# A change to a kernel

A Trainium2 kernel in raw Bass. Each change is traced through the code before it is run; then its result is given, and at the end why.

## The inputs

From the reference program:

~~~python
D_MODEL = 1024
BATCH = 1
SEQ = 256
DEPTH = 2
N_A_LAYERS = DEPTH // 2
N_B_LAYERS = DEPTH - N_A_LAYERS
RMS_EPS = 1e-6
RET_HEADS = D_MODEL // 256
RET_QK_DIM = D_MODEL // RET_HEADS
RET_V_DIM = 2 * D_MODEL // RET_HEADS
RET_IN_WIDTH = 6 * D_MODEL
RET_CHUNK = 128
RET_ROT_BASE = 10000.0
GN_EPS = 1e-6
ATT_HEADS = 16
ATT_HEAD_DIM = D_MODEL // ATT_HEADS
DIL_GROUPS = ((128, 1), (512, 4), (2048, 16))
N_GROUPS = 3
ATT_BLOCK = 128
ROPE_THETA = 500000.0
ROPE_DIMS = ATT_HEAD_DIM // 4
Q_WIDTH = N_GROUPS * ATT_HEADS * ATT_HEAD_DIM
D_FF = 2816
CONV_WIDTH = 3
MEM_LEN = 256
EPS = 1e-6
GLA_HEADS = 4
GLA_DV = 96
GLA_DK = 48
GLA_QK = GLA_HEADS * GLA_DK
GLA_WIDTH = GLA_HEADS * GLA_DV
GLA_GATE_RANK = 16
GLA_TAU = 16.0
GLA_CHUNK = 64
CONV_WIDTH_2 = 256
CONV_K = 3
MLA_HEADS = 6
MLA_NOPE = 64
MLA_ROPE = 32
MLA_V = 64
MLA_Q_RANK = 256
MLA_KV_RANK = 256
MLA_WIDTH = MLA_HEADS * MLA_V
ROPE_BASE = 10000.0
Q_BLOCK = 128
D_MIX = GLA_WIDTH + CONV_WIDTH_2 + MLA_WIDTH
def setup_inputs(seed=0):
    out = dict(first_inputs(seed))
    for name, value in second_inputs(seed + 1).items():
        if name != "x":
            out[name + "_2"] = value
    return out
def setup_inputs(seed=0):
    import zlib
    import numpy as np
    out = dict(_drawn_inputs(seed))
    spreads = {}
    factors = {'kv_norm': 3.264,
     'norm_ffn_post': 2.89,
     'ffn_conv_b': 2.833,
     'norm_mix_2': 4.492,
     'gla_b_gate_2': 44.078,
     'gla_norm_2': 64.0,
     'mla_q_norm_2': 8.0,
     'mla_kv_norm_2': 8.0,
     'norm_xattn_2': 29.041,
     'norm_mem_2': 27.652,
     'norm_final_2': 7.945}
    for name, (base, spread) in spreads.items():
        noise = np.random.default_rng([zlib.crc32(name.encode()), seed]).standard_normal(out[name].shape)
        drawn = base * np.exp(spread * noise) if base else spread * noise
        out[name] = __import__('jax').numpy.asarray(drawn.astype(out[name].dtype))
    for name, factor in factors.items():
        out[name] = (out[name] * factor).astype(out[name].dtype)
    return out
~~~

## The kernel

This version passes the check below. Parts that the changes do not touch are left out, as marked.

~~~python
from contextlib import ExitStack
import numpy as np
import concourse.bass as bass
from concourse import mybir
ALU = mybir.AluOpType
ACT = mybir.ActivationFunctionType
F32 = mybir.dt.float32
F32R = mybir.dt.float32r
I32 = mybir.dt.int32
AX_X = mybir.AxisListType.X
P = 128
SEQ = 256
NT = SEQ // P
D = 1024
KD = D // P
DEPTH = 2
RET_HEADS, RET_QK, RET_V = 4, 256, 512
RET_KT = RET_HEADS * RET_V // P
ATT_HEADS, ATT_HD, GROUPS = 16, 64, ((128, 1), (512, 4), (2048, 16))
# ... lines 20 to 22 left out
ORDER = (0, 2, 1)
PLACES = ((0, 0), (0, 1), (1, 1), (0, 2), (1, 2), (1, 0))
assert all(d == 1 or d % NT == 0 for w, d in GROUPS)
DIL_KEYS = tuple(SEQ if d == 1 else P for w, d in GROUPS)
DIL_W = sum(DIL_KEYS)
PW = 2 * NG * ATT_HD
ITEMS = 2 * NG
D_FF = 2816
# ... lines 31 to 34 left out
GLA_H, GLA_DK, GLA_DV, GLA_C, GLA_RANK, GLA_TAU = 4, 48, 96, 64, 16, 16.0
GQK, GV = GLA_H * GLA_DK, GLA_H * GLA_DV
NCHUNK = SEQ // GLA_C
CONV = 256
MLA_H, NOPE, MROPE, MV = 6, 64, 32, 64
MQK = NOPE + MROPE
MLA_W = MLA_H * MV
RANK = 256
# ... lines 43 to 49 left out
CUT = np.cumsum((0,) + SPLITS)
CW = 2048
# ... lines 52 to 58 stand in the diff
    for h in range(RET_HEADS):
        blocks.append(("block", "ret_w_in", 0, np.concatenate([r(RET_QK) + h * RET_QK, r(RET_QK) + D + h * RET_QK]), r(KD)))
# ... lines 61 to 63 left out
    def ffn(layer):
        for i in range(FF_TILES):
            cols = np.concatenate([r(P) + i * P + half * D_FF for half in range(2)])
# ... lines 67 to 72 left out
    for b in range(PAIRS):
        cols = np.concatenate([r(ATT_HD) + g * gw + (2 * b + h) * ATT_HD for h, g in PLACES])
# ... lines 75 to 84 left out
        for cols in (part(9, 10), part(0, 1, 3), part(2)):
# ... lines 86 to 90 left out
        for cols in (part(11, 12), part(4), pairs(5, 7), pairs(6, 8)):
# ... lines 92 to 99 left out
    chunks, starts, at = [], [], 0
    for kind, name, layer, cols, ks in weight_blocks():
        step = 2 if kind == "out" else KD if len(cols) * KD == CW else 4
# ... lines 103 to 107 left out
COLS = {}
# ... lines 109 to 113 left out
    COLS[_name] = _at
    _at += _n
NCOLS = _at
# ... lines 117 to 120 left out
    ident = np.eye(P, dtype=f)
# ... lines 122 to 145 left out
    after = (same & (tok[:, None] > tok[None, :])).astype(f)
# ... lines 147 to 149 left out
def hybrid_stack(nc, x_in, wstream, cols_d, rows_in, gate_in, mem_in, pos_in, ident_d, ret_in, dil_in, sec_in, out):
    chunks, starts, _ = chunk_plan()
# ... lines 152 to 154 left out
    with ctx:
        def sb(name, shape, dt=F32):
            return ctx.enter_context(nc.sbuf_tensor(name, shape, dt))
        def sem(name):
            return ctx.enter_context(nc.semaphore(name))
        raw = sb("raw", [P, RAW, CW])
        whi = sb("whi", [P, RING, CW], F32R)
        wlo = sb("wlo", [P, RING, CW], F32R)
        x = sb("x", [P, NT, D])
        xn = sb("xn", [P, NT, D])
        ahl = sb("ahl", [P, KD, 2, SEQ], F32R)
        ahi, alo = ahl[:, :, 0, :], ahl[:, :, 1, :]
        bhi = sb("bhi", [P, 2 * KD, SEQ], F32R)
        blo = sb("blo", [P, 2 * KD, SEQ], F32R)
        ident = sb("ident", [P, P])
        cols = sb("cols", [P, NCOLS])
# ... lines 171 to 179 left out
        sq_sum, rstd, var_eps, half = stat[:, 0:8], stat[:, 8:16], stat[:, 16:24], stat[:, 24:32]
# ... lines 181 to 194 left out
        pair = ctx.enter_context(nc.psum_tensor("pair", [P, 2, 2, 512], F32))
        bank = ctx.enter_context(nc.psum_tensor("bank", [P, 4, 512], F32))
# ... lines 197 to 233 left out
        m_gqk, m_gv = cut(1600, NT, 400), cut(2400, NT, GV)
# ... lines 235 to 242 left out
        g_la, g_e, g_E1, g_E2, g_E3 = (cut(7776 + i * 384, NT, GQK) for i in range(5))
# ... lines 244 to 252 left out
        upto, after = tables[:, 384:512], tables[:, 512:640]
# ... lines 254 to 262 left out
        x_in_sem = [sem(f"x_in{t}") for t in range(NT)]
        ident_in, mix_gain_in, cols_in_sem, seeded = sem("ident_in"), sem("mix_gain_in"), sem("cols_in"), sem("seeded")
# ... lines 265 to 267 left out
        half_summed = sem("half_summed")
# ... lines 269 to 274 left out
        hi_ready, lo_ready, chunk_used = sem("hi_ready"), sem("lo_ready"), sem("chunk_used")
        drained_a = [sem(f"drained_by_act{i}") for i in range(2)]
        drained_v = [sem(f"drained_by_dve{i}") for i in range(2)]
        turned, turned_hi, turned_lo = sem("turned"), sem("turned_hi"), sem("turned_lo")
        ssq_ready, var_ready, rstd_ready = sem("ssq_ready"), sem("var_ready"), sem("rstd_ready")
# ... lines 280 to 285 stand in the diff
        rotated = sem("rotated")
# ... lines 287 to 304 left out
        o_split = sem("o_split")
# ... lines 306 to 313 left out
            def up(self, what, k=1):
                self.n[what] = self.n.get(what, 0) + k
                return self.n[what]
            def at(self, what):
                return self.n.get(what, 0)
# ... lines 319 to 340 left out
            return RET_HEADS + (l + 1) * MLA_H + l * MEM_H
# ... lines 342 to 355 stand in the diff
                    sp.wait_ge(lo_ready, ahead + (c - RAW + 1))
                src = wstream[bass.ds(offset + starts[c], P * width[c])].rearrange("(p n) -> p n", p=P)
                sp.dma_start(raw[:, c % RAW, 0:width[c]], src).then_inc(w_landed[c % RAW], 16)
            for c in range(len(FIRST_PARTS), RAW):
                load(c)
            sp.dma_start(cols[:, DEPTH * KD:], cols_d[:, DEPTH * KD:]).then_inc(cols_in_sem, 16)
            sp.dma_start(tables[:, :], ret_in).then_inc(ret_tables_in, 16)
            sp.dma_start(wgate[:, :], gate_in).then_inc(small_in, 16)
            sp.dma_start(posi[:, :], pos_in).then_inc(small_in, 16)
# ... lines 365 to 491 left out
        def _(pe):
            w = Walk()
            def product(out_ap, lhi, llo, rhi, rlo, first, last):
                pe.matmul(out_ap, lhi, rhi, start=first, stop=False, skip_group_check=True)
                pe.matmul(out_ap, lhi, rlo, start=False, stop=False, skip_group_check=True)
                return pe.matmul(out_ap, llo, rhi, start=False, stop=last, skip_group_check=True)
            def begin_block(reader):
                p, _, before = w.next_block(reader)
                if before["a"]:
                    pe.wait_ge(drained_a[p], before["a"])
                if before["v"]:
                    pe.wait_ge(drained_v[p], before["v"])
                return p
            def in_order(rows, t):
# ... lines 506 to 511 stand in the diff
                wd = len(cs)
                left = (KD if len(ks) == 4 else len(ks))
                k = 0
                between = list(between)
                while k < left:
                    c = w.chunk
                    pe.wait_ge(lo_ready, c + 1)
                    slot = c % RING
                    for s in range(len(ks)):
                        if lhs_ready is not None and s % 2 == 0:
                            lhs_ready(k, k + 2)
                        sl = slice(s * wd, (s + 1) * wd)
                        for t in range(NT):
                            mm = product(pair[:, p, t, 0:wd], tile(hi[:, k0 + k, :], t), tile(lo[:, k0 + k, :], t),
                                         whi[:, slot, sl], wlo[:, slot, sl], k == 0, k == left - 1)
                        k += 1
                        if s == len(ks) - 1:
                            mm.then_inc(chunk_used, 1)
                        if s % 2 and between:
                            between.pop(0)()
                    w.chunk += 1
            def features(reader, hi, lo, k0=0, lhs_ready=None, between=()):
                p = begin_block(reader)
                between = list(between)
                for k in range(0, KD, 4):
                    c = w.chunk
                    if c >= len(FIRST_PARTS):
                        pe.wait_ge(lo_ready, c + 1)
                    slot = c % RING
                    for s in range(4):
                        if c == 0 and s == 0:
                            accs = [pair[:, p, f // 2, (f % 2) * SEQ:(f % 2 + 1) * SEQ] for f in range(4)]
                            pe.wait_ge(part_hi, 1)
                            pe.wait_ge(turned_hi, 1)
                            for f in range(4):
                                pe.matmul(accs[f], whi[:, slot, f * P:(f + 1) * P], hi[:, k0, :], start=f % 2 == 0, stop=False, skip_group_check=True)
                            lhs_ready(0, 2)
                            for f in range(4):
                                pe.matmul(accs[f], whi[:, slot, f * P:(f + 1) * P], lo[:, k0, :], start=False, stop=False, skip_group_check=True)
# ... lines 551 to 556 stand in the diff
                        if lhs_ready is not None and s % 2 == 0:
                            lhs_ready(k + s, k + s + 2)
                        for f in range(4):
                            sl = slice(s * 512 + f * P, s * 512 + (f + 1) * P)
                            kk = k0 + k + s
                            mm = product(pair[:, p, f // 2, (f % 2) * SEQ:(f % 2 + 1) * SEQ],
                                         whi[:, slot, sl], wlo[:, slot, sl], hi[:, kk, :], lo[:, kk, :],
                                         k + s == 0 and f % 2 == 0, k + s == KD - 1)
                        if s == 3:
                            mm.then_inc(chunk_used, 1)
# ... lines 567 to 593 stand in the diff
                for k in range(KD):
                    both = ahl[:, k, :, :].rearrange("p c s -> p (c s)")
                    for f in range(2):
                        sl = slice((2 * k + f) * P, (2 * k + f + 1) * P)
# ... lines 598 to 602 left out
                    if k == KD - 1:
                        mm.then_inc(chunk_used, 1)
# ... lines 605 to 611 stand in the diff
                slot = c % RING
                if into is None:
# ... lines 614 to 620 stand in the diff
                    if second_free is not None and i == len(todo) // 2:
                        for free in second_free:
                            pe.wait_ge(*free)
                    if tile_ready is not None and nb == 0 and t == 0:
                        tile_ready(s)
                    k = tiles[s]
                    sl = slice(s * D + nb * 512, s * D + (nb + 1) * 512)
                    tk = slice(t * P, (t + 1) * P)
                    mm = product(into[t][:, nb, :], hi[:, k, tk], lo[:, k, tk], whi[:, slot, sl],
                                 wlo[:, slot, sl], first and s == 0, last and s == len(tiles) - 1)
                    if last and s == len(tiles) - 1 and i < len(todo) - 1:
# ... lines 632 to 638 stand in the diff
            def summed_in_pairs(second_free=None):
                into, sums_read[:] = [], []
                for t in range(NT):
                    if t and second_free is not None:
                        p, _, earlier = w.next_block("v")
                        second_free += [(reader[p], earlier[by]) for reader, by in ((drained_a, "a"), (drained_v, "v")) if earlier[by]]
# ... lines 645 to 647 left out
                    sums_read.append((drained_v[p], w.by[p]["v"]))
                return into
            def nothing():
                pass
            def turn(src, ks, dst):
                for i, k in enumerate(ks):
                    for t in range(NT):
# ... lines 655 to 663 stand in the diff
                elif k == 0 or t and k == 6:
# ... lines 665 to 670 left out
            def keep_warm(dst, n):
                for _ in range(n):
                    pe.transpose(dst, ident[:, :], ident[:, :])
            def next_pair():
                p = w.block % 2
                if w.by[p]["a"]:
                    pe.wait_ge(drained_a[p], w.by[p]["a"])
# ... lines 678 to 687 stand in the diff
                        mm = pe.transpose(bank[:, k // 2, (k % 2 * NT + t) * P:(k % 2 * NT + t + 1) * P],
                                          x[:, t, k * P:(k + 1) * P], ident[:, :])
# ... lines 690 to 698 stand in the diff
                    pe.wait_ge(mem_normed, NT * (l + 1))
# ... lines 700 to 706 left out
            def spread_rows():
# ... lines 708 to 712 left out
            def spread_phases():
# ... lines 714 to 716 left out
                for t in range(NT):
                    rows = slice(t * P // NT, (t + 1) * P // NT)
# ... lines 719 to 722 left out
            pe.wait_ge(seeded, 1)
# ... lines 724 to 731 stand in the diff
                if h:
                    pe.wait_ge(turned_lo, w.at("turn"))
# ... lines 734 to 748 left out
            def ret_turn(h):
                pe.wait_ge(z_ready, h + 1)
                turn(r_z, (0, 1), bank[:, 3, :])
                turn(r_z, (2, 3), bank[:, 0, :])
# ... lines 753 to 759 stand in the diff
                p = (w.block - 1) % 2
# ... lines 761 to 766 left out
            second_free = []
            into = summed_in_pairs(second_free)
            base = w.at("turn") - 2 * (RET_HEADS - 1)
            last = RET_HEADS - 1
            follow = {0: lambda: ret_scores(last), 1: lambda: ret_mix(last), 3: lambda: ret_turn(last)}
            for i in range(RET_KT // 2):
                pe.wait_ge(turned_lo, base + i + 1)
# ... lines 774 to 784 stand in the diff
                    if j:
                        i = j - 1
                        to_model(bhi, blo, (2 * (i % 4), 2 * (i % 4) + 1), i == 0, i == UPS - 1,
                                 tile_ready=lambda s: pe.wait_ge(gv_lo, base + 2 * i + s + 1))
# ... lines 789 to 825 left out
            def dil_pturn(b, h):
                n = 2 * b + h
                pe.wait_ge(p_weighed, 2 * (n + 1))
                for s in range(0, NT * DIL_W, P):
                    mm = pe.transpose(dil_banks(n)[:, s:s + P], d_p[n % 2][:, s:s + P], ident[:, :])
                mm.then_inc(p_turned, 1)
            def dil_mix(b):
                pe.wait_ge(pt_act, 2 * (b + 1))
                pe.wait_ge(pt_dve, 2 * (b + 1))
                pe.wait_ge(drained_a[d_vpair[b][0]], d_vpair[b][1])
                if b and b < PAIRS - 1:
                    pe.wait_ge(o_split, b)
                v = d_v[b % 2]
                todo = [(0, kt, kt, range(NT)) for kt in range(NT)] + [(g, NT + a, qt, (qt,)) for a, g in enumerate(ORDER[1:]) for qt in range(NT)]
                for a, (g, at, kt, qts) in enumerate(todo):
                    for h in range(2):
                        i = PLACES.index((h, g))
                        pt = d_pt[h].rearrange("p (q c) -> p q c", q=NT)[:, qts[0]:qts[-1] + 1, at * P:(at + 1) * P]
                        out_t = mixed_bank(b)[h * ATT_HD:(h + 1) * ATT_HD, qts[0] * P:(qts[-1] + 1) * P].rearrange("p (q c) -> p q c", c=P)
                        mm = pe.matmul(out_t, v[:, kt, i * ATT_HD:(i + 1) * ATT_HD], pt, start=a == 0, stop=a == len(todo) - 1,
# ... lines 846 to 854 stand in the diff
                if b == 0:
# ... lines 856 to 862 left out
                if b >= 2:
# ... lines 864 to 870 stand in the diff
                if b == 0:
                    pe.wait_ge(q_lo, KD)
                tokens("a", ahi, alo, between=steps[8:12], tile=by_phase)
            c = PAIRS - 1
# ... lines 875 to 886 stand in the diff
                return ({"a": drained_a, "v": drained_v}[reader][p], w.by[p][reader])
            for l in range(DEPTH):
                ready = []
# ... lines 890 to 897 left out
                ready = ready[0]
# ... lines 899 to 940 left out
                def gla_scores():
                    pe.wait_ge(gla_act, ga + 6)
                    pe.wait_ge(gla_dve, gd + 6)
                    for h in range(GLA_H):
                        for t in range(NT):
                            i = h * NT + t
                            mm = pe.matmul(bank[:, i // 4, (i % 4) * P:(i % 4 + 1) * P], g_kT[0:GLA_DK, h, t * P:(t + 1) * P],
                                           g_qT[0:GLA_DK, h, t * P:(t + 1) * P], start=True, stop=True)
# ... lines 949 to 962 stand in the diff
                    for h in range(GLA_H):
# ... lines 964 to 1124 left out
                to_model(bhi, blo, (2, 3), False, True, into, tile_ready=lambda s: pe.wait_ge(gv_lo, gv - 1 + s))
                if l + 1 < DEPTH:
                    next_turn(l + 1, 2)
                    next_turn(l + 1, 3)
            assert w.chunk == NCH
# ... lines 1130 to 1137 stand in the diff
                a, b = FIRST_PARTS[c][i:i + 2]
                act.wait_ge(w_landed[c] if b == CW else part_in[part_count(c, a) - 1], 16)
                ins = act.activation(whi[:, c, a:b], raw[:, c, a:b], ACT.Copy)
                ins.then_inc(part_hi, 1)
                if b == CW:
                    act.wait_ge(part_hi, part_count(c, a))
                    act.activation(warm, half[:, 0:1], ACT.Copy).then_inc(hi_ready, 1)
            def split_hi(c):
                while split[0] <= min(c + RING, NCH - 1):
                    n = split[0]
                    act.wait_ge(w_landed[n % RAW], 16 * (n // RAW + 1))
                    if n >= RING:
                        act.wait_ge(chunk_used, n - RING + 1)
                    act.activation(whi[:, n % RING, 0:width[n]], raw[:, n % RAW, 0:width[n]], ACT.Copy).then_inc(hi_ready, 1)
                    split[0] += 1
            def used(k):
                for _ in range(k):
                    split_hi(w.chunk)
                    w.chunk += 1
                act.wait_ge(chunk_used, w.chunk)
            def passed():
                w.chunk += 1
                act.wait_ge(chunk_used, w.chunk)
# ... lines 1161 to 1165 left out
            def row_squares(wait):
                for t in range(NT):
                    row_square(t, wait)
            def added(t):
                act.wait_ge(x_ready, w.up("x"))
            def post_squares(in_pairs=False):
                first, last = (pair[:, w.next_block("v")[0], :, :] if in_pairs else bank[:, 2 * t:2 * t + 2, :] for t in range(NT))
                scratch = post_scratch[:, :, :].rearrange("p t (n c) -> p t n c", n=2)
                w.chunk += 1
                for t, sums in enumerate((first, last)):
                    for nb in range(2):
                        if t and nb:
                            act.wait_ge(chunk_used, w.chunk)
                        else:
# ... lines 1180 to 1196 stand in the diff
                if scale is None:
# ... lines 1198 to 1211 left out
            act.wait_ge(mix_gain_in, 16)
# ... lines 1213 to 1219 left out
            first_rows(3)
# ... lines 1221 to 1227 stand in the diff
                    turn_out([(bhi, k0)], tiles, [COLS["ret_gn_gain"] + k0], bank[:, b, :])
# ... lines 1229 to 1264 left out
            def next_out(l, g):
                act.wait_ge(mem_turned, w.up("mem"))
                for i in range(2):
                    k = 2 * g + i
                    gc = COLS["norm_mem_2"] + l * KD + k
                    ins = act.activation(bhi[:, KD + k, :], bank[:, NEXT_BANKS[g], i * SEQ:(i + 1) * SEQ], ACT.Copy, scale=cols[:, gc:gc + 1])
# ... lines 1271 to 1277 stand in the diff
                def gv_high(i):
                    act.activation(bhi[:, i % KD, :], f_gv[i % 2], ACT.Copy).then_inc(gv_hi, 1)
                for i in range(FF_TILES):
# ... lines 1281 to 1289 left out
                    elif i < FF_TILES - 1:
                        at = fc + i * 4
                        act.wait_ge(gate_scaled, w.up("gate"))
                        act.activation(f_conv[i % 2], f_gate[i % 2], ACT.Identity,
                                       bias=cols[:, at + 3:at + 4], scale=cols[:, at + 2:at + 3]).then_inc(conv_base, 1)
# ... lines 1295 to 1321 left out
                        catch_up()
# ... lines 1323 to 1329 stand in the diff
                ins = act.activation(ahi[:, k, :], bank[:, k // 2, (k % 2) * SEQ:(k % 2 + 1) * SEQ], ACT.Copy,
# ... lines 1331 to 1382 left out
            dil_exp(c, 0)
# ... lines 1384 to 1390 stand in the diff
            ffn(1)
# ... lines 1392 to 1599 left out
        def _(dve):
            w = Walk()
            split = [len(FIRST_PARTS)]
            def split_lo(c):
                while split[0] <= min(c + RING, NCH - 1):
                    n = split[0]
                    dve.wait_ge(hi_ready, n + 1)
                    dve.tensor_tensor(wlo[:, n % RING, 0:width[n]], raw[:, n % RAW, 0:width[n]],
                                      whi[:, n % RING, 0:width[n]].bitcast(F32), ALU.subtract).then_inc(lo_ready, 1)
                    split[0] += 1
            def used(k):
                for _ in range(k):
                    split_lo(w.chunk)
                    w.chunk += 1
                dve.wait_ge(chunk_used, w.chunk)
            def passed():
                w.chunk += 1
                dve.wait_ge(chunk_used, w.chunk)
# ... lines 1618 to 1621 left out
                dve.wait_ge(dve_step, w.up("step"))
            def low_half(lo, src, hi, gcol):
# ... lines 1624 to 1639 stand in the diff
                gains = gain_row[:, :].rearrange("p (n c) -> p n c", n=2)
                xg = xn[:, :, :].rearrange("p t (n c) -> p t n c", n=2)
                sums, done = [], []
                for t in range(NT):
                    if in_pairs:
                        p, n, _ = w.next_block("v")
                        sums.append(pair[:, p, :, :])
                        done.append((drained_v[p], n))
# ... lines 1648 to 1798 left out
            def rope_angles():
# ... lines 1800 to 1814 left out
                step(dve.tensor_scalar(turns, ang, lim, -lim, ALU.min, ALU.max))
# ... lines 1816 to 1822 stand in the diff
                    dve.wait_ge(gv_hi, w.up("gv"))
                    dve.tensor_tensor(blo[:, i % KD, :], f_gv[i % 2], bhi[:, i % KD, :].bitcast(F32), ALU.subtract).then_inc(gv_lo, 1)
# ... lines 1825 to 1867 left out
                        used(1)
# ... lines 1869 to 1875 stand in the diff
                         COLS["norm_mix_pre"] + KD + k).then_inc(q_lo, 1)
# ... lines 1877 to 1962 left out
            dil_max(c, 0)
# ... lines 1964 to 1973 stand in the diff
            for l in range(DEPTH):
# ... lines 1975 to 2229 left out
def kernel(**inputs):
# ... lines 2231 to 2233 left out
    chunks, starts, total = chunk_plan()
    stream = np.empty(total, np.float32)
    for (name, layer, cs, ks), at in zip(chunks, starts):
# ... lines 2237 to 2244 left out
    cols = np.concatenate([tile(a["norm_mix_pre"]), tile(a["kv_norm"]), tile(a["norm_ffn_pre"]), tile(a["ret_gn_gain"]),
                           tile(a["norm_mix_2"]), tile(a["norm_xattn_2"]), tile(a["norm_mem_2"]), tile(gla),
                           tile(a["mla_q_norm_2"]), tile(a["mla_kv_norm_2"]), ff, cw], axis=1)
    post, ffp = a["norm_mix_post"], a["norm_ffn_post"]
    rows = np.stack([post[0], ffp[0], post[1], ffp[1], a["norm_final_2"]])
    gate = np.concatenate([a["gla_w_gate_2"], a["gla_b_gate_2"][:, None, :]], axis=1).transpose(1, 0, 2).reshape(GLA_RANK + 1, -1)
    ident, ret, dil, sec = shape_tables()
# ... lines 2252 to 2255 left out
    args = [nc.dram_tensor(k, v.shape, mybir.dt.from_np(v.dtype), kind="ExternalInput").ap() for k, v in arrays.items()]
    args.append(nc.dram_tensor("out_d", (SEQ, D), F32, kind="ExternalOutput").ap())
# ... lines 2258 to 2260 left out
~~~

## The check

Each version is built for the chip and then run in the instruction-level simulator with its race detector on. The run must end, and the outputs must be finite and agree with the reference within bounds. A version can fail by a data race, a semaphore race, a deadlock, NaN or inf, wrong values, a read of memory that it has not written, or a refusal by the build. The simulator fills memory that was never written with NaN and refuses most reads of bytes that still belong to an earlier tile. The race detector takes semaphore waits and drains, with what follows from them, as order. Queue order serves between TensorE's matmuls and transposes, except in the row-tile case below; on another engine it does not order a compute instruction's write after an earlier compute instruction's read, whatever the distance. It also counts as data races, when nothing orders them, two engines on one PSUM bank and 32-partition quadrant, reads included; two matmuls from different row tiles of one tiling mode into one bank and quadrant; and two Pool instructions in which different Q7 cores both read or both write the same 16 partitions, the cores being counted from each operand's start partition. A wait on an engine's compute instruction covers its earlier compute instructions. Most reads of SBUF or PSUM bytes last written under another tensor's name are refused, padding included.

## Change 1, to the kernel above

~~~diff
--- before.py
+++ after.py
@@ -52,7 +52,7 @@
 RAW = 3
 RING = 3
 FIRST_PARTS = ((0, 512, 1024, 1536, CW), (0, 1024, CW))
-WARM_UP = 12
+WARM_UP = 8
 def weight_blocks():
     r = np.arange
     blocks = []
@@ -280,6 +280,7 @@
         x_ssq, x_rstd_ready = sem("x_ssq"), sem("x_rstd_ready")
         rstd_spread, spread_out = sem("rstd_spread"), sem("spread_out")
         x_half, gv_ready = sem("x_half"), sem("gv_ready")
+        row_hi, row_lo = sem("row_hi"), sem("row_lo")
         rstd_step = sem("rstd_step")
         x_ready, post_ready = sem("x_ready"), sem("post_ready")
         dve_step, act_step = sem("dve_step"), sem("act_step")
@@ -342,14 +343,16 @@
         block = ctx.enter_context(nc.Block())
         @block.sync
         def _(sp):
+            x_rows = x_in.rearrange("(t p) d -> p t d", p=P)
+            sp.dma_start(x[:, :, 0:2 * P], x_rows[:, :, 0:2 * P]).then_inc(x_in_sem[0], 16)
             sp.dma_start(ident[:, :], ident_d).then_inc(ident_in, 16)
-            for t in range(NT):
-                sp.dma_start(x[:, t, :], x_in[t * P:(t + 1) * P, :]).then_inc(x_in_sem[t], 16)
             n = 0
             for c, cuts in enumerate(FIRST_PARTS):
                 src = wstream[starts[c]:starts[c] + P * width[c]].rearrange("(p n) -> p n", p=P)
                 for a, b in zip(cuts, cuts[1:]):
                     sp.dma_start(raw[:, c, a:b], src[:, a:b]).then_inc(w_landed[c] if b == CW else part_in[n], 16)
+                    if n == 0:
+                        sp.dma_start(x[:, :, 2 * P:], x_rows[:, :, 2 * P:]).then_inc(x_in_sem[1], 16)
                     n += 1
             def load(c, ahead=0, offset=0):
                 if c >= RAW:
@@ -506,6 +509,28 @@
                 return rows[:, t * P:(t + 1) * P]
             def by_phase(rows, t):
                 return rows.rearrange("p (j t) -> p j t", t=NT)[:, :, t]
+            def first_tokens(reader, last_turned, tile):
+                p = begin_block(reader)
+                wd = len(chunks[w.chunk][2])
+                for half in range(2):
+                    c = w.chunk
+                    pe.wait_ge(lo_ready, c + 1)
+                    slot = c % RING
+                    for step, s in (("high", 0), ("high", 1), ("low", 0), ("high", 2), ("low", 1), ("high", 3), ("low", 2), ("low", 3)):
+                        k = 4 * half + s
+                        (high_row if step == "high" else low_row)(k)
+                        sl = slice(s * wd, (s + 1) * wd)
+                        for t in range(NT):
+                            o = pair[:, p, t, 0:wd]
+                            if step == "high":
+                                pe.matmul(o, tile(bhi[:, k, :], t), whi[:, slot, sl], start=k == 0, stop=False, skip_group_check=True)
+                                pe.matmul(o, tile(bhi[:, k, :], t), wlo[:, slot, sl], start=False, stop=False, skip_group_check=True)
+                            else:
+                                mm = pe.matmul(o, tile(blo[:, k, :], t), whi[:, slot, sl], start=False, stop=k == KD - 1, skip_group_check=True)
+                        if step == "high" and k == 1:
+                            last_turned()
+                    mm.then_inc(chunk_used, 1)
+                    w.chunk += 1
             def tokens(reader, hi, lo, k0=0, lhs_ready=None, between=(), tile=in_order):
                 p = begin_block(reader)
                 name, layer, cs, ks = chunks[w.chunk]
@@ -551,6 +576,7 @@
                             pe.wait_ge(part_lo, 1)
                             for f in range(4):
                                 pe.matmul(accs[f], wlo[:, slot, f * P:(f + 1) * P], hi[:, k0, :], start=False, stop=False, skip_group_check=True)
+                            first_turn(2, 4)
                             continue
                         if c < len(FIRST_PARTS) and s * 512 in FIRST_PARTS[c]:
                             pe.wait_ge(part_lo, part_count(c, s * 512))
@@ -567,27 +593,25 @@
                         if s % 2 and between:
                             between.pop(0)()
                     w.chunk += 1
-            def up_tile(lhs_ready=None, between=(), merged=True):
+            def up_tile(held=None, between=(), merged=True):
                 p = begin_block("v")
                 between = list(between)
                 c = w.chunk
                 pe.wait_ge(lo_ready, c + 1)
                 slot = c % RING
-                if lhs_ready is not None:
-                    high_ready = w.at("turn") - KD // 2
-                    for step, j in (("low", 0), ("low", 1), ("high", 0), ("low", 2), ("high", 1), ("low", 3), ("high", 2), ("high", 3)):
-                        if step == "low":
-                            pe.wait_ge(turned_hi, high_ready + j + 1)
-                        else:
-                            lhs_ready(2 * j, 2 * j + 2)
-                        for k in (2 * j, 2 * j + 1):
-                            for f in range(2):
-                                sl = slice((2 * k + f) * P, (2 * k + f + 1) * P)
-                                if step == "low":
-                                    mm = pe.matmul(pair[:, p, f, SEQ:2 * SEQ], wlo[:, slot, sl], ahi[:, k, :], start=k == 0, stop=False, skip_group_check=True)
-                                else:
-                                    both = ahl[:, k, :, :].rearrange("p c s -> p (c s)")
-                                    mm = pe.matmul(pair[:, p, f, :], whi[:, slot, sl], both, start=False, stop=k == KD - 1, skip_group_check=True)
+                if held is not None:
+                    order = [("low", k) for k in range(3)] + [i for k in range(KD - 3) for i in (("high", k), ("low", k + 3))] + [("high", k) for k in range(KD - 3, KD)]
+                    for step, k in order:
+                        (high_row if step == "low" else low_row)(k)
+                        for f in range(2):
+                            sl = slice((2 * k + f) * P, (2 * k + f + 1) * P)
+                            if step == "low":
+                                mm = pe.matmul(pair[:, p, f, SEQ:2 * SEQ], wlo[:, slot, sl], ahi[:, k, :], start=k == 0, stop=False, skip_group_check=True)
+                            else:
+                                both = ahl[:, k, :, :].rearrange("p c s -> p (c s)")
+                                mm = pe.matmul(pair[:, p, f, :], whi[:, slot, sl], both, start=False, stop=k == KD - 1, skip_group_check=True)
+                        if (step, k) == ("low", 1):
+                            held()
                     mm.then_inc(chunk_used, 1)
                     w.chunk += 1
                     return
@@ -605,7 +629,7 @@
                     if k % 2 and between:
                         between.pop(0)()
                 w.chunk += 1
-            def to_model(hi, lo, tiles, first, last, into=None, between=(), tile_ready=None, second_free=None, by_tile=False):
+            def to_model(hi, lo, tiles, first, last, into=None, between=(), tile_ready=None, second_free=None):
                 between = list(between)
                 c = w.chunk
                 pe.wait_ge(lo_ready, c + 1)
@@ -614,7 +638,7 @@
                     into = [bank[:, 2 * t:2 * t + 2, :] for t in range(NT)]
                 todo = [(s, nb, t) for s in range(len(tiles)) for nb in range(2) for t in range(NT)]
                 if last:
-                    todo.sort(key=lambda i: (i[0] if by_tile else 0, i[2], i[1]))
+                    todo.sort(key=lambda i: (i[2], i[1]))
                 if second_free is not None:
                     todo.sort(key=lambda i: i[2])
                 for i, (s, nb, t) in enumerate(todo):
@@ -632,7 +656,7 @@
                         mm.then_inc(half_summed, 1)
                     if i == len(todo) - 1:
                         mm.then_inc(chunk_used, 1)
-                    if (i + 1) % (2 if by_tile else 4) == 0 and between:
+                    if (i + 1) % 4 == 0 and between:
                         between.pop(0)()
                 w.chunk += 1
             sums_read = []
@@ -655,9 +679,6 @@
                         o = dst[:, (i * NT + t) * P:(i * NT + t + 1) * P]
                         mm = pe.transpose(o, src[:, t, k * P:(k + 1) * P], ident[:, :])
                 mm.then_inc(turned, 1)
-            def loaded(t, k):
-                if k == 0:
-                    pe.wait_ge(x_in_sem[t], 16)
             def added(t, k):
                 if t and k in (0, 2, 4):
                     pe.wait_ge(x_half, w.up("x_half"))
@@ -678,10 +699,13 @@
                 if w.by[p]["v"]:
                     pe.wait_ge(drained_v[p], w.by[p]["v"])
                 return pair[:, p, 0, 0:P]
-            def turn_rows(x_there, filler=(0, 0, 0), dst=None):
+            def turn_rows(x_there, filler=(0, 0, 0), dst=None, held=None):
                 base = w.at("turn")
                 for t in range(NT):
                     for k in range(KD):
+                        if held is not None and t == NT - 1 and k == KD - 2:
+                            held.append(lambda: last_rows(x_there))
+                            break
                         if k == 0 and filler[t]:
                             keep_warm(bank[:, 0, t * P:(t + 1) * P] if dst is None else dst, filler[t])
                         x_there(t, k)
@@ -690,9 +714,27 @@
                         if t == NT - 1 and k % 2:
                             mm.then_inc(turned, 1)
                 w.up("turn", KD // 2)
+                if held is not None:
+                    w.up("row", KD // 2)
                 if filler[2]:
                     keep_warm(next_pair(), filler[2])
                 return lambda a, b: pe.wait_ge(turned_lo, base + (b + 1) // 2)
+            def last_rows(x_there):
+                for k in (KD - 2, KD - 1):
+                    x_there(NT - 1, k)
+                    mm = pe.transpose(bank[:, k // 2, (k % 2 * NT + NT - 1) * P:(k % 2 * NT + NT) * P],
+                                      x[:, NT - 1, k * P:(k + 1) * P], ident[:, :])
+                mm.then_inc(turned, 1)
+            def high_row(k):
+                if k % 2:
+                    pe.wait_ge(turned_hi, w.at("turn") - KD // 2 + (k + 1) // 2)
+                else:
+                    pe.wait_ge(row_hi, w.at("row") - KD // 2 + k // 2 + 1)
+            def low_row(k):
+                if k % 2:
+                    pe.wait_ge(turned_lo, w.at("turn") - KD // 2 + (k + 1) // 2)
+                else:
+                    pe.wait_ge(row_lo, w.at("row") - KD // 2 + k // 2 + 1)
             def mem_turn(l, half):
                 p = begin_block("v")
                 if half == 0:
@@ -724,8 +766,17 @@
             for _ in range(WARM_UP):
                 pe.matmul(bank[:, 0, 0:P], xn[:, 0, 0:P], xn[:, 0, 0:P], start=True, stop=True)
             pe.wait_ge(ident_in, 16)
-            ready = turn_rows(loaded)
+            def first_turn(a, b):
+                pe.wait_ge(x_in_sem[1 if a else 0], 16)
+                for k in range(a, b):
+                    for t in range(NT):
+                        mm = pe.transpose(bank[:, k // 2, (k % 2 * NT + t) * P:(k % 2 * NT + t + 1) * P], x[:, t, k * P:(k + 1) * P], ident[:, :])
+                    if k % 2:
+                        mm.then_inc(turned, 1)
+            first_turn(0, 2)
+            w.up("turn", KD // 2)
             keep_warm(pair[:, 1, 0, 0:P], 8)
+            ready = lambda a, b: pe.wait_ge(turned_lo, (b + 1) // 2)
             def ret_scores(h):
                 q, k = r_qk[h % 2][:, 0, :], r_qk[h % 2][:, 1, :]
                 pe.wait_ge(rotated, 2 * (h + 1))
@@ -753,7 +804,7 @@
                 w.up("turn", 2)
             r_vpair = {}
             for h in range(RET_HEADS):
-                features("v", ahi, alo, lhs_ready=ready, between=() if h else [nothing, nothing, nothing, spread_rows])
+                features("v", ahi, alo, lhs_ready=ready, between=() if h else [lambda: first_turn(4, KD), nothing, nothing, spread_rows])
                 if h:
                     ret_scores(h - 1)
                 tokens("a", ahi, alo)
@@ -774,11 +825,12 @@
                 to_model(bhi, blo, (2 * i, 2 * i + 1), i == 0, i == RET_KT // 2 - 1, into, second_free=None if i else second_free)
                 follow.get(i, nothing)()
             def ffn(l):
-                ready = turn_rows(added, (4, 9, 2))
+                held = []
+                turn_rows(added, (4, 9, 0), held=held)
                 base = w.at("gv")
                 for j in range(UPS + 1):
                     if j < UPS:
-                        up_tile(ready if j == 0 else None)
+                        up_tile(held[0] if j == 0 else None)
                         up_tile(between=() if j else [nothing, nothing, spread_rows], merged=j < UPS - 1)
                     if l and j == MEM_AT:
                         mem_turn(0, 0)
@@ -846,9 +898,10 @@
                                        skip_group_check=True)
                 mm.then_inc(pair_mixed, 1)
             aside = next_pair()
-            keep_warm(aside, 14)
+            keep_warm(aside, 18)
             pe.wait_ge(post_ready, 2 + 4)
-            ready = turn_rows(added, (0, 2, 10), aside)
+            held = []
+            turn_rows(added, (0, 2, 0), aside, held)
             d_vpair = {}
             for b in range(PAIRS):
                 at = {i: nothing for i in range(12)}
@@ -864,7 +917,10 @@
                     at[0] = lambda c=b - 2: dil_pturn(c, 1)
                     at[2] = lambda c=b - 2: (dil_mix(c), dil_turn(c + 1))
                 steps = [at[i] for i in range(12)]
-                tokens("a", bhi, blo, lhs_ready=ready if b == 0 else None, between=steps[0:4], tile=by_phase)
+                if b == 0:
+                    first_tokens("a", held[0], by_phase)
+                else:
+                    tokens("a", bhi, blo, between=steps[0:4], tile=by_phase)
                 tokens("a", bhi, blo, between=steps[4:8], tile=by_phase)
                 p = (w.block - 1) % 2
                 d_vpair[b] = (p, w.by[p]["a"])
@@ -875,12 +931,41 @@
             second_free = []
             into = summed_in_pairs(second_free)
             steps = [lambda: dil_pturn(c - 1, 1), lambda: (dil_mix(c - 1), dil_turn(c)), lambda: (dil_scores(c, 0), dil_scores(c, 1)),
-                     nothing, lambda: dil_pturn(c, 0), lambda: dil_pturn(c, 1), lambda: dil_mix(c)]
-            for i in range(KD // 2):
-                at_end = i == KD // 2 - 1
-                pe.wait_ge(o_split, 2 * i + 1 if at_end else 2 * (i + 1))
-                to_model(bhi, blo, (KD + 2 * i, KD + 2 * i + 1), i == 0, at_end, into, steps[2 * i:2 * i + 2],
-                         (lambda s: pe.wait_ge(o_split, KD - 1 + s)) if at_end else None, None if i else second_free, at_end)
+                     nothing]
+            for i in range(2):
+                pe.wait_ge(o_split, 2 * (i + 1))
+                to_model(bhi, blo, (KD + 2 * i, KD + 2 * i + 1), i == 0, False, into, steps[2 * i:2 * i + 2],
+                         second_free=None if i else second_free)
+            def dil_out(i, t, nb, ending=None):
+                slot = (w.chunk + i // 2) % RING
+                sl = slice(i % 2 * D + nb * 512, i % 2 * D + (nb + 1) * 512)
+                k, tk = KD + 4 + i, slice(t * P, (t + 1) * P)
+                mm = product(into[t][:, nb, :], bhi[:, k, tk], blo[:, k, tk], whi[:, slot, sl], wlo[:, slot, sl], False, i == 3)
+                if ending is not None:
+                    mm.then_inc(ending, 1)
+            pe.wait_ge(lo_ready, w.chunk + 1)
+            pe.wait_ge(o_split, 6)
+            for t, nb in ((0, 0), (0, 1), (1, 0), (1, 1)):
+                dil_out(0, t, nb)
+            dil_pturn(c, 0)
+            dil_out(1, 0, 0)
+            dil_out(1, 0, 1)
+            dil_pturn(c, 1)
+            pe.wait_ge(lo_ready, w.chunk + 2)
+            pe.wait_ge(o_split, 7)
+            dil_out(2, 0, 0)
+            dil_out(2, 0, 1)
+            dil_mix(c)
+            dil_out(1, 1, 0)
+            dil_out(1, 1, 1, chunk_used)
+            pe.wait_ge(o_split, 8)
+            dil_out(3, 0, 0, half_summed)
+            dil_out(3, 0, 1, half_summed)
+            dil_out(2, 1, 0)
+            dil_out(3, 1, 0, half_summed)
+            dil_out(2, 1, 1)
+            dil_out(3, 1, 1, chunk_used)
+            w.chunk += 2
             ffn(1)
             def drained(reader):
                 p = (w.block - 1) % 2
@@ -949,14 +1034,13 @@
                     mm.then_inc(gla_pe, 1)
                 def gla_states():
                     pe.wait_ge(*gv_done)
-                    for c in range(NCHUNK - 1):
-                        if c == 2:
+                    for c, h in [(c, h) for h in range(GLA_H) for c in (0, 1)] + [(2, h) for h in range(GLA_H)]:
+                        if (c, h) == (2, 0):
                             pe.wait_ge(gla_dve, gd + 8)
                         rows = slice((c % 2) * GLA_C, (c % 2 + 1) * GLA_C)
-                        for h in range(GLA_H):
-                            mm = pe.matmul(bank[0:GLA_DK, (2, 3, 1)[c], h * GLA_DV:(h + 1) * GLA_DV],
-                                           g_E3[rows, c // 2, h * GLA_DK:(h + 1) * GLA_DK],
-                                           m_gv[rows, c // 2, h * GLA_DV:(h + 1) * GLA_DV], start=True, stop=True)
+                        mm = pe.matmul(bank[0:GLA_DK, (2, 3, 1)[c], h * GLA_DV:(h + 1) * GLA_DV],
+                                       g_E3[rows, c // 2, h * GLA_DK:(h + 1) * GLA_DK],
+                                       m_gv[rows, c // 2, h * GLA_DV:(h + 1) * GLA_DV], start=True, stop=True)
                     mm.then_inc(gla_pe, 1)
                 def gla_outputs(t):
                     pe.wait_ge(gla_dve, gd + 9 + 2 * t)
@@ -1130,8 +1214,8 @@
         @block.scalar
         def _(act):
             w = Walk()
+            act.dma_start(cols[:, 0:DEPTH * KD], cols_d[:, 0:DEPTH * KD]).then_inc(mix_gain_in, 16)
             act.wait_ge(pool_init, 3)
-            act.dma_start(cols[:, 0:DEPTH * KD], cols_d[:, 0:DEPTH * KD]).then_inc(mix_gain_in, 16)
             act.activation(warm_exp, ones, ACT.Square).then_inc(act_step, 1)
             split = [len(FIRST_PARTS)]
             def first_hi(c, i):
@@ -1180,17 +1264,19 @@
                             act.wait_ge(half_summed, w.up("half"))
                         i = 2 * t + nb
                         act.activation(scratch[:, t, nb, :], sums[:, nb, :], ACT.Square, accum_out=sq_sum[:, i:i + 1]).then_inc(ssq_ready, 1)
-            def turn_out(dst, tiles, gain, src=None):
+            def turn_out(dst, tiles, gain, src=None, each=False):
                 g = w.up("turn") - 1
                 act.wait_ge(turned, g + 1)
                 for i, k in enumerate(tiles):
                     for hi, gcol in zip(dst, gain):
                         mm = act.activation(hi[0][:, hi[1] + k, :], src[:, i * SEQ:(i + 1) * SEQ], ACT.Copy,
                                             scale=1.0 if gcol is None else cols[:, gcol + k:gcol + k + 1])
+                    if each and i == 0:
+                        mm.then_inc(row_hi, 1)
                 mm.then_inc(turned_hi, 1)
-            def rows_out(dst, gain):
+            def rows_out(dst, gain, each=False):
                 for g in range(KD // 2):
-                    turn_out(dst, (2 * g, 2 * g + 1), gain, bank[:, g, :])
+                    turn_out(dst, (2 * g, 2 * g + 1), gain, bank[:, g, :], each)
             def read_block(dst, cs=None, func=ACT.Copy, scale=None):
                 p, n, _ = w.next_block("a")
                 wd = 512 if cs is None else cs
@@ -1221,7 +1307,8 @@
             first_hi(1, 0)
             first_hi(1, 1)
             split_hi(-1)
-            row_squares(lambda t: act.wait_ge(x_in_sem[t], 16))
+            act.wait_ge(x_in_sem[1], 16)
+            row_squares(lambda t: act.wait_ge(x_in_sem[0], 16))
             def ret_out(h):
                 k0 = 4 * h
                 for tiles, b in (((0, 1), 3), ((2, 3), 0)):
@@ -1271,7 +1358,7 @@
                 ins.then_inc(mem_hi, 1)
             def ffn(l):
                 split_hi(w.chunk - 2)
-                rows_out([(ahi, 0)], [COLS["norm_ffn_pre"] + l * KD])
+                rows_out([(ahi, 0)], [COLS["norm_ffn_pre"] + l * KD], True)
                 row_squares(added)
                 catch_up()
                 fc = COLS["ffn_conv"] + l * FF_TILES * 4
@@ -1323,7 +1410,7 @@
                 post_squares()
             ffn(0)
             w.up("x_rstd", NT)
-            rows_out([(bhi, 0)], [COLS["kv_norm"]])
+            rows_out([(bhi, 0)], [COLS["kv_norm"]], True)
             for k in range(KD):
                 if k % 2 == 0:
                     act.wait_ge(turned_lo, w.at("turn") - KD // 2 + k // 2 + 1)
@@ -1384,7 +1471,7 @@
             dil_exp(c, 1)
             used(1)
             dil_pt(c, 0)
-            passed()
+            w.chunk += 1
             dil_pt(c, 1)
             post_squares(in_pairs=True)
             w.up("x_rstd", NT)
@@ -1624,16 +1711,18 @@
                 if gcol is None:
                     return dve.tensor_tensor(lo, src, hi.bitcast(F32), ALU.subtract)
                 return dve.scalar_tensor_tensor(lo, src, cols[:, gcol:gcol + 1], hi.bitcast(F32), ALU.mult, ALU.subtract)
-            def turn_out(dst, tiles, gain, src):
+            def turn_out(dst, tiles, gain, src, each=False):
                 dve.wait_ge(turned_hi, w.up("turn"))
                 for i, k in enumerate(tiles):
                     for (hi, lo, k0), gcol in zip(dst, gain):
                         ins = low_half(lo[:, k0 + k, :], src[:, i * SEQ:(i + 1) * SEQ], hi[:, k0 + k, :],
                                        None if gcol is None else gcol + k)
+                    if each and i == 0:
+                        ins.then_inc(row_lo, 1)
                 ins.then_inc(turned_lo, 1)
-            def rows_out(dst, gain):
+            def rows_out(dst, gain, each=False):
                 for g in range(KD // 2):
-                    turn_out(dst, (2 * g, 2 * g + 1), gain, bank[:, g, :])
+                    turn_out(dst, (2 * g, 2 * g + 1), gain, bank[:, g, :], each)
             def add_post(in_pairs=False):
                 w.chunk += 1
                 w.up("half", 3)
@@ -1816,7 +1905,7 @@
                 step(dve.scalar_tensor_tensor(tmp16, turns, -1.0, turns, ALU.mult, ALU.max))
                 dve.tensor_scalar(tmp16, tmp16, -1.0, float(np.pi / 2), ALU.mult, ALU.add).then_inc(rope_ready, 1)
             def ffn(l):
-                rows_out([(ahi, alo, 0)], [COLS["norm_ffn_pre"] + l * KD])
+                rows_out([(ahi, alo, 0)], [COLS["norm_ffn_pre"] + l * KD], True)
                 catch_up()
                 fc = COLS["ffn_conv"] + l * FF_TILES * 4
                 def gv_low(i):
@@ -1869,7 +1958,7 @@
                 add_post()
             ffn(0)
             w.up("spread")
-            rows_out([(bhi, blo, 0)], [COLS["kv_norm"]])
+            rows_out([(bhi, blo, 0)], [COLS["kv_norm"]], True)
             for k in range(KD):
                 dve.wait_ge(q_hi, k // 2 + 1)
                 low_half(alo[:, k, :], bank[:, k // 2, (k % 2) * SEQ:(k % 2 + 1) * SEQ], ahi[:, k, :],
@@ -1964,10 +2053,10 @@
             dil_max(c, 1)
             dil_weigh(c, 0)
             dil_weigh(c, 1)
-            used(1)
+            w.chunk += 2
             dil_pt(c, 0)
-            passed()
             dil_pt(c, 1)
+            split_lo(w.chunk - 2)
             dil_osplit(c)
             add_post(in_pairs=True)
             ffn(1)
~~~

### Trace

1. Hunks, in order.
- `WARM_UP` goes 12 → 8. New semaphores `row_hi`, `row_lo`.
- SP loads `x` by columns: 0:256 on `x_in_sem[0]`, the rest on `x_in_sem[1]` after the first weight part.
- `first_tokens` is added: pair banks, `bhi`/`blo`, two chunks.
- `features` calls `first_turn(2, 4)`.
- `up_tile` takes `held` and a new order. `by_tile` and `loaded` go.
- `turn_rows` may hold back two transposes; `last_rows`, `high_row`, `low_row` are added.
- `first_turn` replaces the first `turn_rows`.
- The last two output chunks of the dilated layer become `dil_out` calls.
- `gla_states` loops differently.
- ACT and DVE: earlier cols DMA, an `each` increment per row, moved chunk bookkeeping.

2. Input load. `x[:, :, 0:2 * P]` is [128, 2, 256] on both sides, with partitions in dim 0 only, which is the form the Trainium skill's SBUF page demands. The two DMAs have separate semaphores. `first_turn(0, 2)` waits `x_in_sem[0]` ≥ 16 and reads columns 0:256. `first_turn(2, 4)` and `(4, 8)` wait `x_in_sem[1]` and read 256:1024. ACT waits `x_in_sem[1]`, then `[0]`, before `row_squares`. Every printed reader has its bytes. Other waits on `x_in_sem`, if any, are left out.

3. Can the start lock up? PE: transposes k=0,1 → `turned`=1. In `features`, c=0, s=0 needs `part_hi` 1, `turned_hi` 1, `turned_lo` 1, `part_lo` 1; then `first_turn(2, 4)` gives `turned`=2. s=1 needs `part_lo` 2, then the `between` entry `first_turn(4, KD)` gives 3 and 4. s=2 waits `turned_lo` 2; chunk 1 waits 3 and 4. So part 0 must be split before row pair 1, and part 1 before row pair 2, on both ACT and DVE. On ACT, `first_rows(3)` is followed by `first_hi(1, 0)`, so chunk 0 parts and rows precede it; their exact interleaving is left out, as is DVE's. Nothing printed contradicts the need.

4. Banks at the start. Pair g of rows lies in bank g. While ACT or DVE reads bank 0, PE writes the pair banks; later transposes go to banks 1, 2 and 3, whose readers wait for `turned` 2, 3 and 4. No bank is shared between a writer and a reader.

5. ACT's cols DMA before `pool_init`. Could Pool write `cols`? SP's DMA into the other columns of `cols` has no printed wait for Pool either, and the Pool lines are left out. No printed conflict.

6. Held rows. `turn_rows` for t=1 runs k=0..5, giving three `turned` increments, and breaks at k=6. `last_rows` does k=6,7 with the fourth. `w.up("turn", 4)` therefore agrees. `added(1, 6)` takes its `x_ready` step inside `last_rows`; no other `w.up("x")` falls between. The transposes go to bank 3, columns 128:256 and 384:512, while ACT and DVE read at most bank 2, because pair 3 waits for the fourth `turned`.

7. Counts for rows. ACT: even k increments `row_hi`, odd k `turned_hi`. `high_row(0)` in the first ffn waits `row_hi` ≥ 4−4+1 = 1; `high_row(1)` waits turn base+1; `high_row(6)` waits 4; `high_row(7)` waits base+4. The three uses (`ffn(0)`, kv, `ffn(1)`) pass `each=True` on both engines and bring "row" to 4, 8, 12. Each semaphore has one incrementing engine. `low_row` mirrors this with `row_lo`.

8. `up_tile` order: low 0,1, then `held()`, low 2, high 0, low 3 … high 4, low 7, high 5,6,7. "low" is `wlo` × `ahi` and waits the high row; "high" reads both halves of `ahl` and waits `row_lo`/`turned_lo`, which follows `turned_hi`. Start=True sits on low 0 per bank, clearing the whole bank's bits, so high 0's first half overwrites and its second half adds. That agrees with the PSUM page of the Trainium skill. All 16 steps occur once; the last is high 7 with the stop.

9. Does the held turn make a cycle? PE now waits `lo_ready` for the first ffn chunk before the last transposes, and DVE's `rows_out` for pair 3 needs those. So DVE must split that chunk before `rows_out`. For `ffn(1)`: call the four dilated output chunks o..o+3. The old code ran `used(1)` at o+1, splitting to o+4, then o+2, o+3, and `add_post` to o+4. The new code has `w.chunk += 2` → o+3, then `split_lo(o+1)` → o+4, before `add_post` and `ffn(1)`. Chunk o+4 is the first ffn chunk, so this closes. ACT's `used(1)` still splits o+4 after `chunk_used` ≥ o+2. For `ffn(0)` and kv the earlier `used` calls are partly left out; the same look-ahead of RING = 3 puts that chunk within reach.

10. `first_tokens`. Half 0: high 0, high 1, then `last_turned`, low 0, high 2, low 1, high 3, low 2, low 3. Half 1 is the same with 4..7. Start on k=0 for each t (own banks); the stop is on low 7, the last. `chunk_used` rises once per half on a final matmul. Only pair 0 is readied before the hold, so there is no wait on the held rows. Steps 0..3 for b=0 are no longer called; what `if b == 0:` puts into `at` is left out.

11. Dilated tail. PE at o+2: `lo_ready` o+3, `o_split` 6; tile KD+4+i needs 5+i. `dil_out(0)` and `(1)` have 6, `(2)` waits 7, `(3)` waits 8. The 16 (i, t, nb) products each occur once: i=0 four, i=1 at (0,0),(0,1),(1,0),(1,1), likewise i=2 and i=3. Slots are o+2 for i=0,1 and o+3 for i=2,3. `chunk_used` is raised after (1,1,1), the last use of o+2, and after (3,1,1), the last of o+3. `half_summed` gets three increments, at (3,0,0), (3,0,1), (3,1,0), matching ACT's three waits plus `chunk_used`. Each sum bank is complete at its increment: for (t=1, nb=0), 2 then 3 are done. PE then writes only t=1 banks, or the other nb bank, while ACT reads.

12. Dropped chunk waits. DVE's `dil_pt(c, 0)` no longer waits `chunk_used`. Could it write `d_pt` under `dil_mix(c-1)`? The old `passed()` could not have guarded `dil_pturn(c, 1)`, since `mm.then_inc(chunk_used, 1)` came before that pop; the `p_turned` wait in `dil_pt` is therefore what it relied on, though that body is left out. `dil_pturn(c, ·)` follows `dil_mix(c-1)` on PE, and a wait covers earlier instructions. `split_lo` of o+4 overwrites slot (o+1)%3: `hi_ready` o+5 comes after ACT's wait for `chunk_used` o+2, so the order carries over. `dil_mix(c)` waits `pt_dve`, which comes before `split_lo`, so no cycle forms. `o_split` 7 is waited before `dil_mix(c)`.

13. `gla_states`. c=0 uses rows 0:64 into bank 2, c=1 rows 64:128 into bank 3, c=2 rows 0:64 into bank 1. Alternating row tiles is the hazard the PSUM page warns of, but only within one bank and quadrant; each bank here has one row tile. The `gla_dve` wait still precedes the first bank 1 write. The final increment covers the earlier matmuls.

14. Remaining names. `by_tile`, `loaded` and up_tile's `lhs_ready` have no printed caller left. `first_turn` is defined before `features` is called. The dropped `keep_warm(next_pair(), …)` fed no reader.

15. Weighing. No printed line yields a fault. The riskiest new access is the held transpose into bank 3 behind `lo_ready`; it closes through `split_lo(w.chunk - 2)` for `ffn(1)` and the fourth `turned`. What remains is a possible cycle in unprinted split order at the start, in `ffn(0)` or at kv, or a dropped step for b=0. The forecast is a pass.

Verdict before the run: it passes the check (chance of passing: 82 in 100).

### Result

The version passed the check.

## Why change 1 passed

A near version failed with a data race:

~~~text
PsumBankConflict: PSUM bank conflict (core 0): DVE READ(bank) and the earlier Activation READ(bank) both use PSUM bank 4, partitions 0-31, and nothing orders them: the earlier instruction is Activation instruction #91 and engine DVE is only synchronized with Activation instructions through #90.
Prior Instruction I-8895 : ACT Activation out=[dt.float32r@ahl_set+512:[[4096, 128], [1, 256]]] in=[dt.float32@bank_set+256:[[2048, 128], [1, 256]], 0, dt.float32@cols_set+25:[[306, 128], [1, 1]], 0] func=ActivationFunctionType.Copy  update:S[turned_hi]++1
[cut]
~~~

From that version to this one:

~~~diff
--- before.py
+++ after.py
@@ -601,5 +601,5 @@
                 slot = c % RING
                 if held is not None:
-                    order = [("low", 0), ("low", 1)] + [i for k in range(KD - 2) for i in (("high", k), ("low", k + 2))] + [("high", KD - 2), ("high", KD - 1)]
+                    order = [("low", k) for k in range(3)] + [i for k in range(KD - 3) for i in (("high", k), ("low", k + 3))] + [("high", k) for k in range(KD - 3, KD)]
                     for step, k in order:
                         (high_row if step == "low" else low_row)(k)
@@ -1713,10 +1713,6 @@
                 return dve.scalar_tensor_tensor(lo, src, cols[:, gcol:gcol + 1], hi.bitcast(F32), ALU.mult, ALU.subtract)
             def turn_out(dst, tiles, gain, src, each=False):
-                there = w.up("turn")
+                dve.wait_ge(turned_hi, w.up("turn"))
                 for i, k in enumerate(tiles):
-                    if each and i == 0:
-                        dve.wait_ge(row_hi, w.up("row"))
-                    elif each or i == 0:
-                        dve.wait_ge(turned_hi, there)
                     for (hi, lo, k0), gcol in zip(dst, gain):
                         ins = low_half(lo[:, k0 + k, :], src[:, i * SEQ:(i + 1) * SEQ], hi[:, k0 + k, :],
~~~

The riskiest spot is `turn_out` with `each=True`. Rows `2 * g` and `2 * g + 1` lie in the two halves of one PSUM bank, `bank[:, g, :]`. ACT reads both halves and now announces the first alone with `row_hi`. DVE must not start there.

DVE's `dve.wait_ge(turned_hi, w.up("turn"))` stands before its loop, so it reads only after ACT's second row. `row_lo` then releases PE early after DVE's first row, without letting DVE in early.

The near version replaced that wait, for i == 0, with `dve.wait_ge(row_hi, w.up("row"))`. The message shows the consequence. ACT instruction #91 reads `bank_set+256`, writes `ahl_set+512` and increments `turned_hi`: it is row 1 of pair 0. DVE was ordered only through #90, likely row 0 with its `row_hi`. `pair` takes four banks, so PSUM bank 4 is likely `bank[:, 0, :]`. Disjoint columns do not help.

The deciding rule, one bank and quadrant for two engines with reads included, is in the message and in the Trainium skill's PSUM page, which measured ScalarE reads against VectorE reads. The other hunk changes only PE's order of products.

On a chip. No chip run of this version is shown, and a pass in the simulator leaves that open.

The trace in hindsight. The forecast was right. Step 8's clause that `row_lo`/`turned_lo` "follows `turned_hi`" holds the protecting order, but it was used for PE's operands. Step 4 set PE's writes against the readers, and ACT against DVE inside one bank was not tested as a question. Step 15 ranked the held transpose instead.



Steps 2, 3, 5, 9, 10 and 12 leaned partly on left-out lines: other `x_in_sem` waits, the split order at the start, Pool, the earlier `used` calls, the b = 0 steps and `dil_pt`. The pass settles those doubts for the simulator: no cycle, race or missing product appeared.

To carry over. When a change announces each row of a PSUM bank separately, check that a second engine still waits until the first has finished with the whole bank and quadrant, even if both only read disjoint columns.
